# A change to a kernel

A Trainium2 kernel in raw Bass. Each change is traced through the code before it is run; then its result is given, and at the end why.

## The inputs

From the reference program:

~~~python
D_MODEL = 1024
BATCH = 1
SEQ = 128
DEPTH = 2
DEC_BATCH = 1
DEC_SEQ = 512
PAST_LEN = 128
GRID_W = 64
HEAD_DIM = 64
A_HEADS = 8
A_KV_HEADS = 2
WINDOW = 128
ATTN_BLOCK = 128
B_HEADS = 4
CONV_W = 5
GDN_CHUNK = 64
C_HEADS = 4
HGRN_CHUNK = 64
D_A = A_HEADS * HEAD_DIM
D_KV = A_KV_HEADS * HEAD_DIM
D_B = B_HEADS * HEAD_DIM
D_C = C_HEADS * HEAD_DIM
D_MIX = D_A + D_B + D_C
D_IN = (D_A + 2 * D_KV) + (4 * D_B + 4 * B_HEADS) + 5 * D_C
D_FF = 2816
N_EXPERTS = 8
TOP_K = 2
EXPERT_FF = 1024
ROPE_THETA = 10000.0
NORM_EPS = 1e-5
MASK_VALUE = -1e30
TINY = 1e-30
F32 = jnp.float32
kernel_name = 'hybrid_flow_backbone_step'
~~~

The reference program's inputs, by name, type and shape:

~~~text
x_prompt: float32 [1, 128, 1024]
x_sample: float32 [1, 512, 1024]
cache_k: float32 [1, 2, 128, 2, 64]
cache_v: float32 [1, 2, 128, 2, 64]
state_gdn: float32 [1, 2, 2, 4, 64, 64]
state_hgrn: float32 [1, 2, 2, 4, 64, 64]
c: float32 [1, 1024]
c_ctx: float32 [1024]
w_mod: float32 [2, 1024, 6144]
b_mod: float32 [2, 6144]
w_in: float32 [2, 1024, 3088]
conv_w: float32 [2, 5, 768]
attn_sink: float32 [2, 8]
gdn_a_log: float32 [2, 2, 4]
gdn_dt_bias: float32 [2, 2, 4]
gdn_norm_w: float32 [2, 64]
hgrn_lb: float32 [2, 2, 256]
hgrn_norm_w: float32 [2, 64]
w_out: float32 [2, 1024, 1024]
ln_g: float32 [2, 2, 1024]
ln_b: float32 [2, 2, 1024]
ffn_w1: float32 [1, 1024, 2816]
ffn_w3: float32 [1, 1024, 2816]
ffn_w2: float32 [1, 2816, 1024]
moe_router: float32 [1, 1024, 8]
moe_router_b: float32 [1, 8]
moe_w1: float32 [1, 8, 1024, 1024]
moe_w3: float32 [1, 8, 1024, 1024]
moe_w2: float32 [1, 8, 1024, 1024]
~~~

## The kernel

This version passes the check below. Parts that the changes do not touch are left out, as marked.

~~~python
from contextlib import ExitStack
import numpy as np
import concourse.bass as bass
from concourse import mybir
ALU = mybir.AluOpType
ACT = mybir.ActivationFunctionType
F32 = mybir.dt.float32
F16 = mybir.dt.float16
AX_X = mybir.AxisListType.X
P = 128
D = 1024
KT = D // P
LAT = 512
CTX = 128
NT = LAT + CTX
TT = NT // P
DEPTH = 2
HD = 64
D_IN = 3088
D_FF = 2816
NE = 8
EFF = 1024
CONV = 5
PADW = NT + 6
CVW = NT + 2
SLAB = 256
LEV = 7
SLOTS = 4
ALPHA = (2.0 * DEPTH) ** 0.25
ATT_SCALE = HD ** -0.5
WS = 1024.0
IWS = 1.0 / WS
OFF_BA, OFF_F, OFF_I, OFF_QC, OFF_GC, OFF_GB, OFF_B, OFF_KV = 1792, 1808, 2320, 2576, 2832, 1536, 768, 512
_WIDTH = [("ident", P), ("mean", 1), ("blk", P), ("rot", P), ("hg", 2 * 8 * P),
          ("mk", 2 * 8 * P), ("rev", 2 * P), ("am", 5 * P), ("tie", 64), ("cos", LAT), ("sin", LAT)]
CONST_AT = {}
# ... lines 37 to 40 left out
NCONST = _at
NRES = CONST_AT["cos"][0]
def constant_table():
    t = np.zeros((P, NCONST), np.float32)
    def put(name, a):
        o, w = CONST_AT[name]
        t[:, o:o + w] = np.asarray(a, np.float32).reshape(P, w)
# ... lines 48 to 66 left out
    mk = np.zeros((P, 8, P))
    for lev in range(LEV):
        s = 1 << lev
        mid = (b // (2 * s)) * 2 * s + s - 1
        right = (b % (2 * s)) >= s
        hg[:, lev] = np.where(right, (a > mid) & (a <= b), (a > b) & (a <= mid))
        mk[:, lev] = (a // (2 * s) == b // (2 * s)) & ((a % (2 * s)) < s) & right
    hg[:, 7] = a <= b
    mk[:, 7] = a == b
    put("hg", np.stack([hg, hg[::-1, :, ::-1]], 1))
    put("mk", np.stack([mk, mk[::-1, :, ::-1]], 1))
    put("rev", np.stack([a > b, a < b], 1))
    zero = np.zeros((P, P))
    before = np.where(b >= a, 0.0, -1e30)
    after = np.where(b <= a, 0.0, -1e30)
    put("am", np.stack([zero, before, zero, after, zero], 1))
    e = np.arange(8)
    put("tie", np.broadcast_to((e[None, :] < e[:, None]).reshape(1, 64), (P, 64)))
    return t
def chunk(d, n):
    return 4 if n == 4 else (n if d == 0 else 3 - n)
def cv_col(c):
    return c * P + (2 if c == 4 else 0)
def mod_pieces(x):
    return (2 * x, 2 * x + 1)
def mod_piece(i):
    return (0, i + 8) if i < 16 else (1, i - 16)
def mod_job(x):
    if x.startswith("*mp"):
        l, i = mod_piece(int(x[3:]))
        return f"{l}.mp{i}"
    l, i = mod_piece(4 * int(x[3:]))
    return f"{l}.mt{i // 4}"
def psum_plan():
# ... lines 101 to 104 left out
    for l in range(DEPTH):
# ... lines 106 to 116 left out
                if l == 0 and x % 2 == 0:
                    j.append("*mt" + str(x // 2 - 1))
        j += [f"l2{t}" for t in range(4)] + [f"kv{t}" for t in range(TT)] + ["gate"]
        for n in range(5):
            j += [f"grow{n}", f"brow{n}", f"G{n}", f"KQ{n}"]
            for v in range(LEV):
                j += [f"W{n}_{v}"] + ([f"T{n}__{v}"] if 0 < v < LEV - 1 else []) + ([f"TT{n}_{v}"] if v else [])
            j += [f"uw{n}", f"vn{n}", f"gs{n}"]
        for n in range(5):
            j += [f"hk{n}"]
            for x in range(5):
                if x < 4:
                    j.append(f"E{n}_{x}")
                if x >= 1:
                    j += [f"P{n}_{x - 1}_0", f"P{n}_{x - 1}_1"]
            j += [f"hs{n}"]
        j += [f"rs{t}" for t in range(4)] + [f"wo{m}" for m in range(KT)] + ["mean1", "var1"]
# ... lines 134 to 144 left out
        for l, at in loops.items():
# ... lines 146 to 169 left out
        for l, at in loops.items():
# ... lines 171 to 182 left out
def release(l, what):
    if what.startswith("wo"):
        return f"{l}.wo{2 * int(what[2]) + 1}"
    return f"{l}." + {"qa0": "q1", "qa1": "q3", "kv": "va", "b0": "b1", "b1": "b3", "b2": "b5",
                      "gb": "gb1", "ba": "ba", "f0": "f0b", "f1": "f1b", "i": "ib", "qc": "qc1", "gc": "gc1"}[what]
def backbone_kernel(nc, x_prompt, x_sample, cache_k, cache_v, state_gdn, state_hgrn, c, c_ctx, w_mod, b_mod, w_in,
# ... lines 189 to 191 left out
    PS, PS_BASE = psum_plan()
    WP, WP_BASE, WNAMES, SPLIT, SPLIT_BASE = weight_plan()
    SLABS = [D_FF // SLAB, NE * EFF // SLAB]
    A_BASE = [0, 2 * SLABS[0]]
    ES = EFF // SLAB
    ctx = ExitStack()
    with ctx:
        def sb(name, shape):
            return ctx.enter_context(nc.sbuf_tensor(name, shape, F32))
        def sem(name):
            return ctx.enter_context(nc.semaphore(name))
# ... lines 203 to 205 left out
        arena = sb("arena", [P, KT * NT + 5 * NT])
        extra = sb("extra", [P, 2560])
        wbuf = sb("wbuf", [P, 3, 2048])
        PADN, CVN = 6 * PADW, 6 * CVW
# ... lines 210 to 217 left out
        SG = sb("SG", [P, 4, P])
        SH = sb("SH", [P, 4, P])
# ... lines 220 to 231 left out
        modrow = sb("modrow", [P, 1024])
        wr16 = sb("wr16", [P, KT * NE])
        ps = ctx.enter_context(nc.psum_tensor("ps", [P, SLOTS, 1024], F32))
        def mem(t, at, *shape):
            v = t[:, at:at + int(np.prod(shape))]
            if len(shape) == 2:
                return v.rearrange("p (a b) -> p a b", a=shape[0])
            if len(shape) == 3:
                return v.rearrange("p (a b c) -> p a b c", a=shape[0], b=shape[1])
            return v
        def cst(name, *shape):
            o, w = CONST_AT[name]
            return mem(const, o, *(shape + (w // int(np.prod(shape)),)))
        def parts(v, *shape):
            h = v.bitcast(F16)
            n = int(np.prod(shape))
            return [h[:, i * n:(i + 1) * n].rearrange("p (a b) -> p a b", a=shape[0]) for i in range(2)]
# ... lines 249 to 254 left out
        hg, mk, rev = cst("hg", 2, 8), cst("mk", 2, 8), cst("rev", 2)
# ... lines 256 to 259 left out
        kd = mem(mix, 2 * TT * 256, 8, HD)
        qg = mem(mix, 2 * TT * 256 + 512, 4, P)
        cv = mem(mix, PADN, 6, CVW)
# ... lines 263 to 277 left out
        SPLIT_IN = [mem(arena, 2048 * i, 2048) for i in range(2)]
        SPLIT_OUT = [mem(mix, 2048 * i, 2048) for i in range(2)]
        FFN_AT = PADN + CVN + 6 * NT + TT * 768 - 3 * 2048
        SPLIT_FFN = [mem(mix, FFN_AT + 2048 * i, 2048) for i in range(3)]
        assert rt + 815 <= FFN_AT
        o2 = parts(mem(arena, 3200, KT * NT), KT, NT)
        cosT, sinT = mem(arena, 4096, LAT), mem(arena, 4096 + LAT, LAT)
        rtmp = mem(extra, 0, LAT)
        yacc = mem(arena, 0, KT, NT)
        xin = mem(arena, 0, TT, D)
        qk = mem(arena, KT * NT, 5, NT)
        a_s = [mem(arena, 1024 * i, 2, 512) for i in range(2)]
        a_pT = [mem(arena, 2048 + 1024 * i, 2, 512) for i in range(2)]
        lf2 = mem(arena, 0, TT * 512)
        sqb = mem(arena, 0, 4, CVW)
        rsb = [mem(arena, 4 * CVW + CVW * i, CVW) for i in range(2)]
        osq = mem(arena, 0, 4, NT)
        orb = [mem(arena, 4 * NT, NT), mem(extra, 0, NT)]
        EG, DM, LT, T_, Tt, Wb, AT = [mem(arena, 1024 * i, 8, P) for i in range(7)]
        vb = mem(arena, 7168, 8, HD)
        kbg = mem(arena, 7680, 8, HD)
        CS = [mem(extra, 1024 * i, 8, P) for i in range(2)]
        vnew = mem(extra, 2048, 8, HD)
        Eb = [mem(arena, 1024 * i, 8, P) for i in range(2)]
        QE = [mem(arena, 2048 + 896 * i, 7, P) for i in range(2)]
        KE = [mem(arena, 3840 + 896 * i, 7, P) for i in range(2)]
        PM = mem(arena, 5632, 8, P)
        AH = mem(arena, 6656, 8, P)
        QB = mem(arena, 7680, 4, P)
        KK = mem(extra, 0, 2, 256)
        KTt = mem(extra, 512, 4, P)
        KD = mem(extra, 1024, 2, 256)
        RV = mem(extra, 1536, 2, 256)
        lbrow = mem(extra, 0, 2, 512)
        rows = mem(extra, 1024, 3, P)
        LA, BETA, ZA, SP, BG, EGL, GC, EGC = (gates[:, i] for i in range(8))
# ... lines 314 to 325 left out
        OUTS = 16 * 6
        block = ctx.enter_context(nc.Block())
        class Lane:
            def __init__(self, eng, chain):
                self.eng, self.chain, self.made, self.took = eng, chain, {}, {}
            def do(self, ins, to=None):
                s = to or self.chain
                self.made[s] = self.made.get(s, 0) + 1
                ins.then_inc(sg[s], 1)
                self.eng.wait_ge(sg[s], self.made[s])
            def need(self, s, n=1):
                self.took[s] = self.took.get(s, 0) + n
                self.eng.wait_ge(sg[s], self.took[s])
            def full(self, job):
                slot, turn = PS[job]
                self.eng.wait_ge(ps_full[slot], turn + 1)
                return ps[:, slot]
            def free(self, ins, job):
                slot, turn = PS[job]
                ins.then_inc(ps_free[slot], 1)
                self.eng.wait_ge(ps_free[slot], turn + 1)
            def done(self, job):
                slot, turn = PS[job]
                self.eng.wait_ge(ps_free[slot], turn + 1)
        def wpiece(slot, n=256):
            return wbuf[:, slot, 0:8 * n].rearrange("p (k n) -> p k n", k=KT)
        IN_PIECES = ["qa0", "qa1", "kv", "b0", "b1", "b2", "gb", "ba", "f0", "f1", "i", "qc", "gc"]
        OUT_PIECES = ["wo0", "wo1", "wo2", "wo3"]
        def split_of(what):
            if what in IN_PIECES:
                i = IN_PIECES.index(what)
                return SPLIT_IN[i % 2], (16 if what == "ba" else 256), (IN_PIECES[i - 2] if i >= 2 else None)
            i = OUT_PIECES.index(what)
            return SPLIT_OUT[i % 2], 256, (OUT_PIECES[i - 2] if i >= 2 else None)
        def split_parts(what):
            region, n, _ = split_of(what)
            return parts(region[:, 0:KT * n], KT, n)
        def heads_of(state, f):
            return state.rearrange("d (r f) k v -> f k (d r) v", f=2)[f]
        def diag(S, f):
            return S[f * HD:(f + 1) * HD, :, f * HD:(f + 1) * HD]
        def per_half(v, f):
            return v[:, 4 * f:4 * f + 4].rearrange("p (d r) i -> p d r i", d=2)
        def per_dir(v, d):
            return v.rearrange("p (f e r) i -> p f e r i", f=2, e=2)[:, :, d]
        def gate_of(v, d, c):
            return v[:, d, 4 * c:4 * c + 4].rearrange("p (r f) -> p f r", r=2)
        def last_row(d):
            return P - 1 if d == 0 else 0
        xo = [(x_sample, t * P) for t in range(4)] + [(x_prompt, 0)]
        yo = [(y_sample, t * P) for t in range(4)] + [(y_prompt, 0)]
        groups = ((0, 0, LAT), (1, LAT, NT))
        def window(n):
            if n == 4:
                return None, 0, P, LAT, None
            if n == 0:
                return 2 * P, 0, 3 * P, 0, 2 * P
            return 0, P, (4 if n < 3 else 3) * P, (n - 1) * P, 0
        units = [(n, t) for n in range(5) for t in range(4)]
        @block.sync
        def _(sp):
# ... lines 387 to 391 left out
            def freed(slot):
                if last[slot] is None:
                    return
                l, what = last[slot]
                if what == "ffn":
                    sp.wait_ge(sg["w_lo"], SPLIT_BASE[l] + 3 * (SLABS[l] - 1) + slot + 1)
                elif what.startswith("mod"):
                    bank, turn = PS[f"{l}.mp{what[3:]}"]
                    sp.wait_ge(ps_full[bank], turn + 1)
                else:
                    sp.wait_ge(sg["w_lo"], SPLIT[f"{l}.{what}"] + 1)
# ... lines 403 to 408 left out
                def cols(w, off, n):
                    return w[l].rearrange("(k p) n -> p k n", p=P)[:, :, off:off + n]
# ... lines 411 to 430 left out
            def slab(l, w1, w3, w2, i):
                for slot, src, dst in ((0, w1, wpiece(0)), (1, w3, wpiece(1)),
                                       (2, w2, wbuf[:, 2, :].rearrange("p (t n) -> p t n", t=2))):
                    sp.wait_ge(sg["w_lo"], i * 3 + (SPLIT_BASE[l] + slot - 2))
                    sp.dma_start(dst, src).then_inc(w_full[slot], 64)
# ... lines 436 to 463 left out
            L = Lane(sp, None)
# ... lines 465 to 471 left out
        def _(pool):
            L = Lane(pool, "pool_chain")
# ... lines 474 to 479 left out
            def lower(l, what):
                L.need("w_hi")
                _, n, _ = split_of(what)
                L.do(g.tensor_tensor(split_parts(what)[1], wpiece(WP[f"{l}.{what}"][0], n), split_parts(what)[0],
                                     ALU.subtract), "w_lo")
            for l in range(DEPTH):
# ... lines 486 to 488 left out
                if l:
                    pool.wait_ge(sg["out_done"], OUTS * l)
                pool.dma_start(mem(arena, 4096, 2 * LAT), table[:, NRES:NCONST]).then_inc(sg["rope_in"], 16)
                pool.dma_start(cachek[:, :], cache_k[0, l].rearrange("t g d -> t (g d)")).then_inc(sg["cache_in"], 16)
                pool.dma_start(cachev[:, :], cache_v[0, l].rearrange("t g d -> t (g d)")).then_inc(sg["cache_in"], 16)
# ... lines 494 to 506 left out
                for n in range(5):
                    if n:
                        L.done(f"{l}.gs{n - 1}")
                    for d in range(2):
                        cc = chunk(d, n)
                        for dst, src, sc in ((vb, vtok, BETA), (kbg, ktok, BG), (kd, ktok, EGL)):
                            L.do(g.tensor_tensor(per_dir(dst, d), src[:, cc].rearrange("p (r f j) -> p f r j", r=2, f=2),
                                                 gate_of(sc, d, cc).unsqueeze(3).broadcast_to([P, 2, 2, HD]), ALU.mult))
                    L.need("eg_ready")
                    for f in range(2):
                        r0, r1 = f * HD, (f + 1) * HD
                        for d in range(2):
                            cc = cv_col(chunk(d, n))
                            L.do(g.tensor_tensor(qg[r0:r1, 2 * d:2 * d + 2, :], cv[r0:r1, 0:2, cc:cc + P],
                                                 EG[r0:r1, f * 4 + 2 * d:f * 4 + 2 * d + 2, :], ALU.mult),
                                 "vk_ready" if f and d else None)
                    L.done(f"{l}.G{n}")
                    for v in range(LEV):
                        if v == 2:
                            L.need("t_ready")
                        if v > 2:
                            L.done(f"{l}.TT{n}_{v - 2}")
                        for f in range(2):
                            L.do(g.tensor_tensor(per_half(CS[v % 2], f), per_half(LT, f),
                                                 mk[:, :, v].unsqueeze(2).broadcast_to([P, 2, 2, P]), ALU.mult),
                                 "cs_ready" if f else None)
                L.done(f"{l}.gs4")
                for n in range(5):
                    L.done(f"{l}.hk{n}")
                    L.do(g.tensor_tensor(KD, KK, RV, ALU.mult), "kd_ready")
                    for x in range(4):
                        L.done(f"{l}.E{n}_{x}")
                        if x >= 2:
                            L.done(f"{l}.P{n}_{x - 2}_1")
                        L.do(g.tensor_tensor(KE[x % 2], Eb[x % 2][:, 0:7, :],
                                             KTt[:, x].unsqueeze(1).broadcast_to([P, 7, P]), ALU.mult), "ke_ready")
                    L.done(f"{l}.hs{n}")
                for S, dst in ((SG, new_sg), (SH, new_sh)):
                    for f in range(2):
                        pool.dma_start(heads_of(dst[0, l], f), diag(S, f)).then_inc(sg["out_done"], 16)
# ... lines 547 to 552 left out
                def slab(i, e, i0):
                    for j in range(3):
                        pool.wait_ge(sg["w_hi"], i * 3 + (sbase + j + 1 + 3 * i0))
                        v = parts(SPLIT_FFN[j], KT, 256)
                        g.tensor_tensor(v[1], wpiece(j), v[0], ALU.subtract).then_inc(sg["w_lo"], 1)
                    if l % 2:
                        for t in range(2):
                            pool.wait_ge(ps_free[t], i * 3 + (base[t] + 1 + 3 * i0))
                            g.tensor_tensor(gbuf[:, t], gbuf[:, t], combB[:, e], ALU.mult).then_inc(sg["g_comb"], 1)
                    for t in range(2):
                        pool.wait_ge(sg["a_hi"], i * 2 + (A_BASE[l] + t + 1 + 2 * i0))
                        g.tensor_tensor(a2[1][:, t], gbuf[:, t], a2[0][:, t], ALU.subtract).then_inc(sg["a_lo"], 1)
                for e in range(NE if l % 2 else 1):
                    with pool.Fori(0, ES if l % 2 else SLABS[0]) as s:
# ... lines 567 to 570 left out
        def _(act):
            L = Lane(act, "act_chain")
            a = nc.scalar
            def copy(dst, src, job=None, scale=1.0):
                ins = a.activation(dst, src, ACT.Copy, scale=scale)
                L.free(ins, job) if job else L.do(ins)
            def upper(l, what):
                slot, turn = WP[f"{l}.{what}"]
                _, n, before = split_of(what)
                act.wait_ge(w_full[slot], 64 * (turn + 1))
                L.do(a.activation(wpiece(slot, n), wpiece(slot, n), ACT.Copy, scale=WS))
                if before:
                    L.full(release(l, before))
                L.do(a.activation(split_parts(what)[0], wpiece(slot, n), ACT.Copy), "w_hi")
            def upper_h(l, shift, scale, each):
                for k in range(KT):
                    if each:
                        L.need("x_ready")
                    for g_, a0, a1 in groups:
                        L.do(a.activation(h2[0][:, k, a0:a1], xT[:, k, a0:a1], ACT.Identity,
                                          scale=modT[:, l, scale + k, g_:g_ + 1], bias=modT[:, l, shift + k, g_:g_ + 1]),
                             "hi_ready" if g_ else None)
            def mod_row(l, i):
                j = f"{l}.mp{i}"
                copy(modrow[0:2, (i % 4) * 256:(i % 4 + 1) * 256], L.full(j)[0:2, 0:256], j)
# ... lines 596 to 625 left out
            for l in range(DEPTH):
                J = lambda name: f"{l}.{name}"
# ... lines 628 to 665 left out
                def exps(x):
                    n, t = units[x]
                    w = window(n)[2]
                    sm = small[:, x % 2]
                    L.need("sm_in")
                    for f in range(2):
                        L.do(a.activation(a_s[x % 2][:, f, 0:w], a_s[x % 2][:, f, 0:w], ACT.Exp, bias=sm[:, 2 + f:3 + f],
                                          accum_out=sm[:, 4 + f:5 + f]))
                    L.do(a.activation(sm[:, 6:8], sm[:, 6:8], ACT.Exp), "sm_exp")
# ... lines 675 to 700 left out
                for t in range(TT):
                    s = L.full(J(f"kv{t}"))
                    copy(ktok[:, t, :], s[:, 0:256])
                    copy(vtok[:, t, :], s[:, 256:512], J(f"kv{t}"))
                s = L.full(J("gate"))[:, 0:80].rearrange("p (d k n) -> p d k n", d=2, k=2)
                L.do(a.activation(EGC, s[:, :, 0], ACT.Exp))
                L.do(a.activation(EGL, s[:, :, 1], ACT.Exp), "v_exp")
                for n in range(5):
                    if n:
                        L.done(J(f"gs{n - 1}"))
                    s = L.full(J(f"grow{n}"))
                    L.do(a.activation(EG, s.rearrange("p (m i) -> p m i", m=8), ACT.Exp), "eg_ready")
                    L.need("dm_in")
                    L.do(a.activation(DM, DM, ACT.Exp), "dm_exp")
                    for v in range(1, LEV):
                        j = J(f"W{n}_{v}")
                        copy(Wb, L.full(j).rearrange("p (m i) -> p m i", m=8), j)
                    s = L.full(J(f"uw{n}"))
                    copy(u_b, s[:, 0:512].rearrange("p (m i) -> p m i", m=8))
                    copy(wT_b, s[:, 512:1024].rearrange("p (m i) -> p m i", m=4), J(f"uw{n}"))
                L.done(J("gs4"))
                for n in range(5):
                    if n:
# ... lines 724 to 727 left out
                    s = L.full(J(f"hk{n}"))
                    copy(KTt, s[:, 0:512].rearrange("p (m i) -> p m i", m=4))
                    L.free(a.activation(RV, s[:, 512:1024].rearrange("p (m i) -> p m i", m=2), ACT.Exp), J(f"hk{n}"))
                    for x in range(4):
                        if x >= 2:
                            L.done(J(f"P{n}_{x - 2}_1"))
                        j = J(f"E{n}_{x}")
                        L.free(a.activation(Eb[x % 2], L.full(j).rearrange("p (m i) -> p m i", m=8), ACT.Exp), j)
# ... lines 736 to 749 left out
                def norm(i):
                    L.done(J(f"mean{i}"))
                    L.do(a.activation(hT[:, :, :], xT[:, :, :], ACT.Square), "sq_ready")
                    j = J(f"var{i}")
                    L.free(a.activation(rstd, L.full(j)[:, 0:NT], ACT.Ln, bias=eps[:, 0:1]), j)
                    L.do(a.activation(rstd, rstd, ACT.Exp, scale=-0.5), "rstd_ready")
# ... lines 756 to 814 left out
        def _(dve):
            L = Lane(dve, "dve_chain")
            v_ = nc.vector
            def tt(o, x, y, op, to=None, job=None):
                ins = v_.tensor_tensor(o, x, y, op)
                L.free(ins, job) if job else L.do(ins, to)
            def ts(o, x, s1, op0, s2=None, op1=ALU.bypass, to=None, job=None):
                ins = v_.tensor_scalar(o, x, s1, s2, op0, op1)
                L.free(ins, job) if job else L.do(ins, to)
            def stt(o, x, s, y, op0, op1, to=None, job=None):
                ins = v_.scalar_tensor_tensor(out=o, in0=x, scalar=s, in1=y, op0=op0, op1=op1)
                L.free(ins, job) if job else L.do(ins, to)
# ... lines 827 to 838 left out
            def modulate(l, shift, scale):
                for k in range(KT):
                    for g, a0, a1 in groups:
                        ts(htmp[:, a0:a1], xT[:, k, a0:a1], modT[:, l, scale + k, g:g + 1], ALU.mult,
                           modT[:, l, shift + k, g:g + 1], ALU.add)
                    L.need("hi_ready")
                    tt(h2[1][:, k, :], htmp, h2[0][:, k, :], ALU.subtract, to="h_ready")
                ts(xT[:, :, :], xT[:, :, :], ALPHA, ALU.mult)
            def norm(l, i):
                j = f"{l}.mean{i}"
                tt(xT[:, :, :], xT[:, :, :], L.full(j)[:, 0:NT].unsqueeze(1).broadcast_to([P, KT, NT]), ALU.subtract, job=j)
                L.need("rstd_ready")
                tt(xT[:, :, :], xT[:, :, :], rstd.unsqueeze(1).broadcast_to([P, KT, NT]), ALU.mult)
                for k in range(KT):
                    at = P + (l * 2 + i - 1) * KT + k
                    ts(xT[:, k, :], xT[:, k, :], par[:, at:at + 1], ALU.mult, par[:, 32 + at:33 + at], ALU.add,
                       to="xn_ready" if (l, i) == (DEPTH - 1, 2) else "x_ready")
            def mod_chunk(l, c):
                j = f"{l}.mt{c}"
                M = modT[:, l, 8 * c:8 * c + 8, :]
                s = L.full(j)[:, 0:16].rearrange("p (t g) -> p t g", g=2)
                b = par[:, 48 * l + 8 * c:48 * l + 8 * c + 8].unsqueeze(2).broadcast_to([P, 8, 2])
                tt(M, s, b, ALU.add, job=j)
                if c % 3 == 1:
                    ts(M, M, 1.0, ALU.add, to="mod_ready" if (l, c) == (0, 1) else None)
                if c % 3 == 2:
                    ts(M, M, IWS, ALU.mult)
            mod_chunk(0, 0)
            mod_chunk(0, 1)
            for l in range(DEPTH):
                J = lambda name: f"{l}.{name}"
# ... lines 870 to 905 left out
                def divide(x):
                    w = window(units[x][0])[2]
                    sm, S = small[:, x % 2], a_s[x % 2]
                    L.need("sm_exp")
                    tt(sm[:, 8:10], sm[:, 4:6], sm[:, 6:8], ALU.add)
                    L.do(v_.reciprocal(sm[:, 10:12], sm[:, 8:10]))
                    for f in range(2):
                        ts(S[:, f, 0:w], S[:, f, 0:w], sm[:, 10 + f:11 + f], ALU.mult, to="prob_ready" if f else None)
# ... lines 914 to 935 left out
                def by_head(v):
                    return v[:, l * 8:l * 8 + 8].rearrange("p (d h) -> p d h", d=2).unsqueeze(2).broadcast_to([P, 2, TT, 4])
                def four(v):
                    return v.rearrange("p d (t h) -> p d t h", t=TT)
# ... lines 940 to 956 left out
                tt(BG, BETA, EGC, ALU.mult, to="g_ready")
                def update(S, slot, weight, job, n, tile):
                    for d in range(2):
                        cc = chunk(d, n) * P
                        tt(hT[:, tile:tile + 2, cc:cc + P], hT[:, tile:tile + 2, cc:cc + P],
                           slot[:, d * 256:d * 256 + 256].rearrange("p (r i) -> p r i", r=2), ALU.add)
                    if n == 3:
                        L.free(v_.memset(S[:, :, :], 0.0), job)
                        return
                    for f in range(2):
                        r0, r1 = f * HD, (f + 1) * HD
                        for x in range(4):
                            stt(S[r0:r1, x, r0:r1], S[r0:r1, x, r0:r1], weight(f, x)[r0:r1],
                                slot[r0:r1, 512 + x * HD:512 + (x + 1) * HD], ALU.mult, ALU.add,
                                job=job if (f, x) == (1, 3) else None)
                L.need("o_zero")
                for n in range(5):
                    s = L.full(J(f"grow{n}")).rearrange("p (m i) -> p m i", m=8)
                    L.need("eg_ready")
                    for d in range(2):
                        gg = gate_of(GC, d, chunk(d, n)).unsqueeze(3).broadcast_to([P, 2, 2, P])
                        tt(per_dir(DM, d), per_dir(s, d), gg, ALU.subtract, job=J(f"grow{n}") if d else None)
                    ts(DM, DM, 0.0, ALU.min, to="dm_in")
                    L.need("dm_exp")
                    for f in range(2):
                        tt(per_half(DM, f), per_half(DM, f), inc.unsqueeze(2).broadcast_to([P, 2, 2, P]), ALU.mult)
                    eight = lambda j: L.full(J(j)).rearrange("p (m i) -> p m i", m=8)
                    tt(LT, DM, eight(f"brow{n}"), ALU.mult, job=J(f"brow{n}"))
                    tt(LT, LT, eight(f"G{n}"), ALU.mult, job=J(f"G{n}"))
                    tt(AT, DM, eight(f"KQ{n}"), ALU.mult, job=J(f"KQ{n}"))
                    idb = ident.unsqueeze(1).broadcast_to([P, 8, P])
                    tt(T_, idb, eight(f"W{n}_0"), ALU.subtract, job=J(f"W{n}_0"))
                    tt(Tt, idb, CS[0], ALU.subtract, to="t_ready")
                    for v in range(1, LEV):
                        if v < LEV - 1:
                            tt(T_, T_, eight(f"T{n}__{v}"), ALU.subtract, job=J(f"T{n}__{v}"))
                        tt(Tt, Tt, eight(f"TT{n}_{v}"), ALU.subtract, job=J(f"TT{n}_{v}"))
                    L.done(J(f"uw{n}"))
                    s = L.full(J(f"vn{n}"))
                    tt(vnew, u_b, s[:, 0:512].rearrange("p (m i) -> p m i", m=8), ALU.subtract, job=J(f"vn{n}"))
                    update(SG, L.full(J(f"gs{n}")), lambda f, x: EG[:, f * 4 + x, last_row(x // 2):last_row(x // 2) + 1],
                           J(f"gs{n}"), n, 4)
                for n in range(5):
                    L.need("kk_exp")
                    ts(KK, KK, -1.0, ALU.mult, 1.0, ALU.add, to="kk_ready")
                    def weigh_q(x):
                        d, r = divmod(x, 2)
                        cc = chunk(d, n) * P
                        L.done(J(f"E{n}_{x}"))
                        q = qc[:, r, cc:cc + P]
                        tt(QE[x % 2], Eb[x % 2][:, 0:7, :], q.unsqueeze(1).broadcast_to([P, 7, P]), ALU.mult)
                        tt(QB[:, x], Eb[x % 2][:, 7, :], q, ALU.mult)
                        L.do(v_.tensor_copy(ebl[:, x:x + 1], Eb[x % 2][:, 7, last_row(d):last_row(d) + 1]), "qe_ready")
                    weigh_q(0)
                    for x in range(4):
# ... lines 1012 to 1066 left out
        def _(pe):
            L = Lane(pe, None)
            mm_, tr_ = nc.tensor.matmul, nc.tensor.transpose
            def open_(job):
                slot, turn = PS[job]
                if turn:
                    pe.wait_ge(ps_free[slot], turn)
                return ps[:, slot]
            def close(ins, job):
                ins.then_inc(ps_full[PS[job][0]], 1)
            def piece(name):
                slot, turn = WP[name]
                pe.wait_ge(w_full[slot], 64 * (turn + 1))
                return wpiece(slot)
            def mm(o, w, x, first=True, last=True):
                return mm_(o, w, x, start=first, stop=last, skip_group_check=True)
            def wide(s, w, x, first, last):
                mm(s[:, 0:LAT], w, x[:, 0:LAT], first, last)
                return mm(s[:, LAT:NT], w, x[:, LAT:NT], first, last)
            def split_piece(l, what):
                pe.wait_ge(sg["w_lo"], SPLIT[f"{l}.{what}"] + 1)
                return split_parts(what)
            def three(s, w, x, first, last):
                wide(s, w[0], x[0], first, False)
                wide(s, w[0], x[1], False, False)
                return wide(s, w[1], x[0], False, last)
            def project(l, what, job, lo, x, arriving=False):
                w = split_piece(l, what)
                s = open_(job)
                for k in range(KT):
                    if arriving:
                        L.need("h_ready")
                    ins = three(s, [v[:, k, lo:lo + P] for v in w], [v[:, k] for v in x], k == 0, k == KT - 1)
                close(ins, job)
            cvec = siluc[:, :].rearrange("p (g k) -> p k g", g=2)
            def mod_piece_job(l, i):
                w = piece(f"{l}.mod{i}")
                s = open_(f"{l}.mp{i}")
                for k in range(KT):
                    ins = mm(s[0:2, 0:256], cvec[:, k], w[:, k], k == 0, k == KT - 1)
                close(ins, f"{l}.mp{i}")
            def mod_turn(l, c):
                s = open_(f"{l}.mt{c}")
                L.done(f"{l}.mp{4 * c + 3}")
                for k in range(KT):
                    ins = tr_(s[:, 2 * k:2 * k + 2], modrow[0:2, k * P:(k + 1) * P], ident[0:2, 0:2])
                close(ins, f"{l}.mt{c}")
# ... lines 1114 to 1129 left out
            for l in range(DEPTH):
                J = lambda name: f"{l}.{name}"
# ... lines 1132 to 1135 left out
                def tokens(job, w, cols, tiles):
                    s = open_(job)
                    lo, hi = cols
                    n = hi - lo
                    for i, t in enumerate(tiles):
                        for k in range(KT):
                            for a_, b_ in ((0, 0), (0, 1), (1, 0)):
                                ins = mm(s[:, i * n:(i + 1) * n], h2[a_][:, k, t * P:(t + 1) * P], w[b_][:, k, lo:hi],
                                         k + a_ + b_ == 0, (k, a_) == (KT - 1, 1))
                    close(ins, job)
# ... lines 1146 to 1170 left out
                def score(x):
                    n, t = units[x]
                    cache_at, band_at, w, tok, _ = window(n)
                    s = open_(J(f"S{n}_{t}"))
                    for f in range(2):
                        r0, r1 = f * HD, (f + 1) * HD
                        q = qk[r0:r1, t, n * P:(n + 1) * P]
                        band = w - (P if cache_at is not None else 0)
                        ins = mm(s[:, f * 512 + band_at:f * 512 + band_at + band], q, qk[r0:r1, 4, tok:tok + band])
                        if cache_at is not None:
                            ins = mm(s[:, f * 512 + cache_at:f * 512 + cache_at + P], q, cachekT[r0:r1, :])
                    close(ins, J(f"S{n}_{t}"))
# ... lines 1183 to 1216 left out
                for t in range(TT):
                    s = open_(J(f"kv{t}"))
                    cc = cv_col(t)
                    for i in range(4):
                        ins = tr_(s[:, i * P:(i + 1) * P], cv[:, 2 + i, cc:cc + P], ident)
                    close(ins, J(f"kv{t}"))
                L.need("la_ready")
# ... lines 1224 to 1226 left out
                    ins = mm(s[:, d * 40 + 20:d * 40 + 40], rev[:, d], LA[:, d])
                close(ins, J("gate"))
                if l == 0:
                    pe.wait_ge(sg["state_in"], 64)
                else:
                    pe.wait_ge(sg["state_in"], 128)
                problems = [(f, d, r) for f in range(2) for d in range(2) for r in range(2)]
                L.done(J("gate"))
                for n in range(5):
                    def gate_row(v, d, r, f):
                        at = 4 * chunk(d, n) + 2 * r + f
                        return v[:, d, at:at + 1].broadcast_to([P, P])
                    def at(m):
                        return slice(m * P, (m + 1) * P)
                    s = open_(J(f"grow{n}"))
                    for m, (f, d, r) in enumerate(problems):
                        ins = mm(s[:, at(m)], gate_row(LA, d, r, f), inc[:, d])
                    close(ins, J(f"grow{n}"))
                    s = open_(J(f"brow{n}"))
                    for m, (f, d, r) in enumerate(problems):
                        ins = mm(s[:, at(m)], gate_row(BETA, d, r, f), ident)
                    close(ins, J(f"brow{n}"))
                    for job, first_tile in ((J(f"G{n}"), 2), (J(f"KQ{n}"), 0)):
                        s = open_(job)
                        for m, (f, d, r) in enumerate(problems):
                            cc = cv_col(chunk(d, n))
                            r0, r1 = f * HD, (f + 1) * HD
                            ins = mm(s[:, at(m)], cv[r0:r1, 2 + r, cc:cc + P], cv[r0:r1, first_tile + r, cc:cc + P])
                        close(ins, job)
                    L.need("cs_ready")
                    s = open_(J(f"W{n}_0"))
                    for m in range(8):
                        ins = mm(s[:, at(m)], CS[0][:, m], ident)
                    close(ins, J(f"W{n}_0"))
                    for v in range(1, LEV):
                        L.need("cs_ready")
                        if v == 1:
                            L.need("t_ready")
                        else:
                            L.done(J(f"TT{n}_{v - 1}"))
                        s = open_(J(f"W{n}_{v}"))
                        for m in range(8):
                            ins = mm(s[:, at(m)], CS[v % 2][:, m], T_[:, m])
                        close(ins, J(f"W{n}_{v}"))
                        L.done(J(f"W{n}_{v}"))
                        if v < LEV - 1:
                            s = open_(J(f"T{n}__{v}"))
                            for m in range(8):
                                ins = mm(s[:, at(m)], Tt[:, m], Wb[:, m])
                            close(ins, J(f"T{n}__{v}"))
                        s = open_(J(f"TT{n}_{v}"))
                        for m in range(8):
                            ins = mm(s[:, at(m)], Wb[:, m], Tt[:, m])
                        close(ins, J(f"TT{n}_{v}"))
                    L.need("vk_ready")
                    L.done(J(f"TT{n}_{LEV - 1}"))
                    s = open_(J(f"uw{n}"))
                    for m, (f, d, r) in enumerate(problems):
                        mm(s[:, m * HD:(m + 1) * HD], Tt[:, m], vb[:, m])
                        x = 2 * d + r
                        ins = mm(s[f * HD:(f + 1) * HD, 512 + x * P:512 + (x + 1) * P], kbg[:, m], Tt[:, m])
                    close(ins, J(f"uw{n}"))
                    L.done(J(f"uw{n}"))
                    s = open_(J(f"vn{n}"))
                    if n:
                        L.done(J(f"gs{n - 1}"))
                    for x in range(4):
                        for f in range(2):
                            m = f * 4 + x
                            ins = mm(s[:, m * HD:(m + 1) * HD], wT_b[:, x], SG[:, x, f * HD:(f + 1) * HD])
                    close(ins, J(f"vn{n}"))
                    L.done(J(f"vn{n}"))
                    L.done(J(f"KQ{n}"))
                    s = open_(J(f"gs{n}"))
                    for x in range(4):
                        mm(s[:, at(x)], SG[:, x], qg[:, x], True, False)
                        for f in range(2):
                            mm(s[f * HD:(f + 1) * HD, at(x)], vnew[:, f * 4 + x], AT[:, f * 4 + x], False, True)
                    for x in range(4):
                        for f in range(2):
                            ins = mm(s[f * HD:(f + 1) * HD, 512 + x * HD:512 + (x + 1) * HD], kd[:, f * 4 + x],
                                     vnew[:, f * 4 + x])
                    close(ins, J(f"gs{n}"))
                for n in range(5):
                    L.need("kk_ready")
                    s = open_(J(f"hk{n}"))
                    for x in range(4):
                        tr_(s[:, x * P:(x + 1) * P], KK[:, x // 2, (x % 2) * P:(x % 2 + 1) * P], ident)
# ... lines 1315 to 1317 left out
                    def exponents(x):
                        d, r = divmod(x, 2)
                        s = open_(J(f"E{n}_{x}"))
                        for b in range(2):
                            ins = mm(s[:, b * 512:(b + 1) * 512], lf[:, chunk(d, n), x * P:(x + 1) * P], hg[:, d, 4 * b:4 * b + 4])
                        close(ins, J(f"E{n}_{x}"))
# ... lines 1324 to 1365 left out
                def over_features(job, x):
                    s = open_(job)
                    for k in range(KT):
                        ins = wide(s, mean, x[:, k], k == 0, k == KT - 1)
                    close(ins, job)
# ... lines 1371 to 1403 left out
                    def down(m, t):
                        return three(ps[:, m % 4], [v[:, t, m * P:(m + 1) * P] for v in w2], [v[:, t] for v in a2],
                                     t == 0, t == 1)
# ... lines 1407 to 1434 left out
PAR_DMAS = 16
_INS = ["x_prompt", "x_sample", "cache_k", "cache_v", "state_gdn", "state_hgrn", "c", "c_ctx", "w_mod", "b_mod", "w_in",
        "conv_w", "attn_sink", "gdn_a_log", "gdn_dt_bias", "gdn_norm_w", "hgrn_lb", "hgrn_norm_w", "w_out", "ln_g", "ln_b",
        "ffn_w1", "ffn_w3", "ffn_w2", "moe_router", "moe_router_b", "moe_w1", "moe_w3", "moe_w2"]
_OUTS = [(1, CTX, D), (1, LAT, D), (1, DEPTH, CTX, 2, HD), (1, DEPTH, CTX, 2, HD), (1, DEPTH, 2, 4, HD, HD),
         (1, DEPTH, 2, 4, HD, HD)]
def kernel(**inputs):
# ... lines 1442 to 1445 left out
    for name in _INS + ["table"]:
        a = np.ascontiguousarray(constant_table() if name == "table" else inputs[name])
        arrays[f"in_{name}"] = a
        args.append(nc.dram_tensor(f"in_{name}", a.shape, mybir.dt.from_np(a.dtype), kind="ExternalInput").ap())
    for i, shape in enumerate(_OUTS):
        args.append(nc.dram_tensor(f"out_{i}", shape, F32, kind="ExternalOutput").ap())
# ... lines 1452 to 1455 left out
~~~

## The check

Each version is built for the chip and then run in the instruction-level simulator with its race detector on. The run must end, and the outputs must be finite and agree with the reference within bounds. A version can fail by a data race, a semaphore race, a deadlock, NaN or inf, wrong values, a read of memory that it has not written, or a refusal by the build. The simulator fills memory that was never written with NaN and refuses most reads of bytes that still belong to an earlier tile.

## Change 1, to the kernel above

~~~diff
--- before.py
+++ after.py
@@ -85,6 +85,8 @@
     return t
 def chunk(d, n):
     return 4 if n == 4 else (n if d == 0 else 3 - n)
+def problem(f, d, r):
+    return 4 * d + 2 * f + r
 def cv_col(c):
     return c * P + (2 if c == 4 else 0)
 def mod_pieces(x):
@@ -120,7 +122,9 @@
         for n in range(5):
             j += [f"grow{n}", f"brow{n}", f"G{n}", f"KQ{n}"]
             for v in range(LEV):
-                j += [f"W{n}_{v}"] + ([f"T{n}__{v}"] if 0 < v < LEV - 1 else []) + ([f"TT{n}_{v}"] if v else [])
+                j += [f"W{n}_{v}_{d}" for d in range(2)] if v else [f"W{n}_0"]
+                for d in range(2 if v else 0):
+                    j += ([f"T{n}_{v}_{d}"] if v < LEV - 1 else []) + [f"TT{n}_{v}_{d}"]
             j += [f"uw{n}", f"vn{n}", f"gs{n}"]
         for n in range(5):
             j += [f"hk{n}"]
@@ -293,7 +297,8 @@
         rsb = [mem(arena, 4 * CVW + CVW * i, CVW) for i in range(2)]
         osq = mem(arena, 0, 4, NT)
         orb = [mem(arena, 4 * NT, NT), mem(extra, 0, NT)]
-        EG, DM, LT, T_, Tt, Wb, AT = [mem(arena, 1024 * i, 8, P) for i in range(7)]
+        EG, DM, LT, T_, Tt, Wb0, AT = [mem(arena, 1024 * i, 8, P) for i in range(7)]
+        Wb = [Wb0, mem(modrow, 0, 8, P)]
         vb = mem(arena, 7168, 8, HD)
         kbg = mem(arena, 7680, 8, HD)
         CS = [mem(extra, 1024 * i, 8, P) for i in range(2)]
@@ -365,9 +370,13 @@
         def diag(S, f):
             return S[f * HD:(f + 1) * HD, :, f * HD:(f + 1) * HD]
         def per_half(v, f):
-            return v[:, 4 * f:4 * f + 4].rearrange("p (d r) i -> p d r i", d=2)
+            return v.rearrange("p (d g r) i -> p d g r i", d=2, g=2)[:, :, f]
+        def blocks(v, d, lev, side):
+            return v[:, 4 * d:4 * d + 4].rearrange("p m (b h s) -> p (m b) h s", h=2, s=1 << lev)[:, :, side ^ d]
+        def packed(s, lev):
+            return s[:, 0:256].rearrange("p (b s) -> p b s", s=1 << lev)
         def per_dir(v, d):
-            return v.rearrange("p (f e r) i -> p f e r i", f=2, e=2)[:, :, d]
+            return v[:, 4 * d:4 * d + 4].rearrange("p (f r) i -> p f r i", f=2)
         def gate_of(v, d, c):
             return v[:, d, 4 * c:4 * c + 4].rearrange("p (r f) -> p f r", r=2)
         def last_row(d):
@@ -518,18 +527,20 @@
                         for d in range(2):
                             cc = cv_col(chunk(d, n))
                             L.do(g.tensor_tensor(qg[r0:r1, 2 * d:2 * d + 2, :], cv[r0:r1, 0:2, cc:cc + P],
-                                                 EG[r0:r1, f * 4 + 2 * d:f * 4 + 2 * d + 2, :], ALU.mult),
+                                                 EG[r0:r1, problem(f, d, 0):problem(f, d, 0) + 2, :], ALU.mult),
                                  "vk_ready" if f and d else None)
                     L.done(f"{l}.G{n}")
                     for v in range(LEV):
                         if v == 2:
                             L.need("t_ready")
                         if v > 2:
-                            L.done(f"{l}.TT{n}_{v - 2}")
-                        for f in range(2):
-                            L.do(g.tensor_tensor(per_half(CS[v % 2], f), per_half(LT, f),
-                                                 mk[:, :, v].unsqueeze(2).broadcast_to([P, 2, 2, P]), ALU.mult),
-                                 "cs_ready" if f else None)
+                            L.done(f"{l}.TT{n}_{v - 2}_1")
+                        if v:
+                            L.do(g.memset(Wb[v % 2], 0.0))
+                        for d in range(2):
+                            L.do(g.tensor_tensor(CS[v % 2][:, 4 * d:4 * d + 4], LT[:, 4 * d:4 * d + 4],
+                                                 mk[:, d, v].unsqueeze(1).broadcast_to([P, 4, P]), ALU.mult),
+                                 "cs_ready" if d else None)
                 L.done(f"{l}.gs4")
                 for n in range(5):
                     L.done(f"{l}.hk{n}")
@@ -713,8 +724,9 @@
                     L.need("dm_in")
                     L.do(a.activation(DM, DM, ACT.Exp), "dm_exp")
                     for v in range(1, LEV):
-                        j = J(f"W{n}_{v}")
-                        copy(Wb, L.full(j).rearrange("p (m i) -> p m i", m=8), j)
+                        for d in range(2):
+                            j = J(f"W{n}_{v}_{d}")
+                            copy(blocks(Wb[v % 2], d, v, 0), packed(L.full(j), v), j)
                     s = L.full(J(f"uw{n}"))
                     copy(u_b, s[:, 0:512].rearrange("p (m i) -> p m i", m=8))
                     copy(wT_b, s[:, 512:1024].rearrange("p (m i) -> p m i", m=4), J(f"uw{n}"))
@@ -988,13 +1000,14 @@
                     tt(T_, idb, eight(f"W{n}_0"), ALU.subtract, job=J(f"W{n}_0"))
                     tt(Tt, idb, CS[0], ALU.subtract, to="t_ready")
                     for v in range(1, LEV):
-                        if v < LEV - 1:
-                            tt(T_, T_, eight(f"T{n}__{v}"), ALU.subtract, job=J(f"T{n}__{v}"))
-                        tt(Tt, Tt, eight(f"TT{n}_{v}"), ALU.subtract, job=J(f"TT{n}_{v}"))
+                        for d in range(2):
+                            for M, side, j in ([(T_, 0, J(f"T{n}_{v}_{d}"))] if v < LEV - 1 else []) + [(Tt, 1, J(f"TT{n}_{v}_{d}"))]:
+                                V = blocks(M, d, v, side)
+                                tt(V, V, packed(L.full(j), v), ALU.subtract, job=j)
                     L.done(J(f"uw{n}"))
                     s = L.full(J(f"vn{n}"))
                     tt(vnew, u_b, s[:, 0:512].rearrange("p (m i) -> p m i", m=8), ALU.subtract, job=J(f"vn{n}"))
-                    update(SG, L.full(J(f"gs{n}")), lambda f, x: EG[:, f * 4 + x, last_row(x // 2):last_row(x // 2) + 1],
+                    update(SG, L.full(J(f"gs{n}")), lambda f, x: EG[:, problem(f, x // 2, x % 2), last_row(x // 2):last_row(x // 2) + 1],
                            J(f"gs{n}"), n, 4)
                 for n in range(5):
                     L.need("kk_exp")
@@ -1230,8 +1243,15 @@
                     pe.wait_ge(sg["state_in"], 64)
                 else:
                     pe.wait_ge(sg["state_in"], 128)
-                problems = [(f, d, r) for f in range(2) for d in range(2) for r in range(2)]
+                problems = [(f, d, r) for d in range(2) for f in range(2) for r in range(2)]
                 L.done(J("gate"))
+                def merge(s, w, x, d, lev, side):
+                    for i in range(4):
+                        m = 4 * d + i
+                        n_ = 1 << lev
+                        ins = mm(s[:, i * 64:(i + 1) * 64].rearrange("p (b s) -> p b s", s=n_), w[:, m],
+                                 x[:, m].rearrange("p (b h s) -> p b h s", h=2, s=n_)[:, :, side ^ d])
+                    return ins
                 for n in range(5):
                     def gate_row(v, d, r, f):
                         at = 4 * chunk(d, n) + 2 * r + f
@@ -1260,26 +1280,24 @@
                     close(ins, J(f"W{n}_0"))
                     for v in range(1, LEV):
                         L.need("cs_ready")
-                        if v == 1:
-                            L.need("t_ready")
-                        else:
-                            L.done(J(f"TT{n}_{v - 1}"))
-                        s = open_(J(f"W{n}_{v}"))
-                        for m in range(8):
-                            ins = mm(s[:, at(m)], CS[v % 2][:, m], T_[:, m])
-                        close(ins, J(f"W{n}_{v}"))
-                        L.done(J(f"W{n}_{v}"))
-                        if v < LEV - 1:
-                            s = open_(J(f"T{n}__{v}"))
-                            for m in range(8):
-                                ins = mm(s[:, at(m)], Tt[:, m], Wb[:, m])
-                            close(ins, J(f"T{n}__{v}"))
-                        s = open_(J(f"TT{n}_{v}"))
-                        for m in range(8):
-                            ins = mm(s[:, at(m)], Wb[:, m], Tt[:, m])
-                        close(ins, J(f"TT{n}_{v}"))
+                        for d in range(2):
+                            if v > 1:
+                                L.done(J(f"T{n}_{v - 1}_{d}"))
+                            elif d == 0:
+                                L.need("t_ready")
+                            s = open_(J(f"W{n}_{v}_{d}"))
+                            close(merge(s, CS[v % 2], T_, d, v, 0), J(f"W{n}_{v}_{d}"))
+                        for d in range(2):
+                            L.done(J(f"W{n}_{v}_{d}"))
+                            if v > 1:
+                                L.done(J(f"TT{n}_{v - 1}_{d}"))
+                            if v < LEV - 1:
+                                s = open_(J(f"T{n}_{v}_{d}"))
+                                close(merge(s, Tt, Wb[v % 2], d, v, 0), J(f"T{n}_{v}_{d}"))
+                            s = open_(J(f"TT{n}_{v}_{d}"))
+                            close(merge(s, Wb[v % 2], Tt, d, v, 1), J(f"TT{n}_{v}_{d}"))
                     L.need("vk_ready")
-                    L.done(J(f"TT{n}_{LEV - 1}"))
+                    L.done(J(f"TT{n}_{LEV - 1}_1"))
                     s = open_(J(f"uw{n}"))
                     for m, (f, d, r) in enumerate(problems):
                         mm(s[:, m * HD:(m + 1) * HD], Tt[:, m], vb[:, m])
@@ -1292,7 +1310,7 @@
                         L.done(J(f"gs{n - 1}"))
                     for x in range(4):
                         for f in range(2):
-                            m = f * 4 + x
+                            m = problem(f, x // 2, x % 2)
                             ins = mm(s[:, m * HD:(m + 1) * HD], wT_b[:, x], SG[:, x, f * HD:(f + 1) * HD])
                     close(ins, J(f"vn{n}"))
                     L.done(J(f"vn{n}"))
@@ -1301,11 +1319,11 @@
                     for x in range(4):
                         mm(s[:, at(x)], SG[:, x], qg[:, x], True, False)
                         for f in range(2):
-                            mm(s[f * HD:(f + 1) * HD, at(x)], vnew[:, f * 4 + x], AT[:, f * 4 + x], False, True)
+                            mm(s[f * HD:(f + 1) * HD, at(x)], vnew[:, problem(f, x // 2, x % 2)], AT[:, problem(f, x // 2, x % 2)], False, True)
                     for x in range(4):
                         for f in range(2):
-                            ins = mm(s[f * HD:(f + 1) * HD, 512 + x * HD:512 + (x + 1) * HD], kd[:, f * 4 + x],
-                                     vnew[:, f * 4 + x])
+                            ins = mm(s[f * HD:(f + 1) * HD, 512 + x * HD:512 + (x + 1) * HD], kd[:, problem(f, x // 2, x % 2)],
+                                     vnew[:, problem(f, x // 2, x % 2)])
                     close(ins, J(f"gs{n}"))
                 for n in range(5):
                     L.need("kk_ready")
~~~

### Trace

1. The diff, in order.
- `problem(f,d,r)=4*d+2*f+r` is new.
- `psum_plan` gets W, T and TT jobs split by d.
- `Wb` becomes two buffers: arena 5120..6144 and `modrow` 0..1024.
- `per_half` and `per_dir` are re-indexed; `blocks` and `packed` are new.
- Pool: the `qg` index, a memset of `Wb[v % 2]`, and the CS mask written per d.
- ACT copies W through strided views. DVE subtracts halves in place. The `update` index changes.
- PE: the `problems` order, `merge`, a new wait set, and the vn and gs indices.

2. Does every user of the eight-way axis move to the new order? `problems` iterates d, f, r, so m=4d+2f+r, which equals `problem`. `per_dir(v,d)` is `v[:,4d:4d+4]` as (f r), and `gate_of` gives [P,f,r], so vb, kbg, kd and DM agree. `per_half` takes g=f out of (d g r), giving [P,2,2,128] against `inc` [P,2,1,P]. For f=1, d=0, r=1, m=3: grow, brow, G, KQ, vb, kbg, u_b, vn, AT, kd and EG all use 3. `wT_b` and SG remain on x=2d+r, and `problem(f,x//2,x%2)` turns x=1, f=1 into 3. The uw job writes wT at x with f=0 on partitions 0..63 and f=1 on 64..127, which are different quadrants. The axis is consistent in the printed lines.

3. Are the views the same shape and order? Level 1 has s=2: `merge` writes 64 columns as b=32, s=2 from `x[:,m]` as (32,2,2) with h=side^d. Four matmuls fill columns 0..256. `packed` reads 128 blocks of 2; `blocks` has (m b)=4*32=128 blocks of 2. Level 3: s=8, 8 blocks per m, 32 in all. Level 6: s=64, b=1, 4 blocks of 64. In `(m b)` the b stride 2s times its count 64/s is 128, the m stride, so the merge is one regular step. Operands are at most partition plus two dims. Output lies in one bank, fp32, with no reach past 256 columns, and every byte read was written.

4. Do the halves hold all nonzero terms? `mk` for d=0 has row a in the left half and column b in the right. `mm` gives w.T @ x, so W=CS^T T: rows right, columns left, since T is block diagonal of size s before level v. Side 0 is right. T·W has left columns, again side 0 for `T_`. W^T·Tt is its transpose, with columns on the right, side 1. For d=1 both axes are reversed, hence `side ^ d`. The untouched columns would only have had zero subtracted. In Wb the other half must be zero, as it is the stationary operand of TT and all its columns enter as rows of the result; the memset supplies this.

5. Is the memset ordered before the copies? Pool runs `L.do(g.memset(...))`, which waits on its own completion, then the two masks; the second raises `cs_ready`. PE takes one `cs_ready` per v, counts unchanged at 7 per n. ACT copies only after `L.full(W{n}_{v}_0)`, which PE closes after that need. So memset, cs_ready, W, copy is a chain, for v=1 through 6.

6. Can the memset hit a live Wb? At v=3 it clears Wb[1], last read by T1 and TT1; Pool waited for `TT{n}_1_1`, the last PE job of that level, freed by DVE after `ps_full`. The Trainium skill's TensorE page says matmuls start and complete in program order, so the d=0 reads are over too. v=6 clears Wb[0] after TT4_1. v=1 of the next n clears Wb[1], last used at v=5, behind `L.done(gs{n-1})`. v=2 clears Wb[0], last used at v=6, behind the same wait. CS[v%2] is covered likewise: W_{v-2} precedes TT_{v-2}_1, and CS[0] at v=2 is behind `t_ready`, raised after DVE read CS[0] and W0 was consumed.

7. Does `modrow` still hold module rows? ACT fills partitions 0..1 in `mod_row` and PE transposes read them. The printed mt entries are appended in the layer-0 attention phase, ahead of `gate` and `grow0`. Forty pieces across twenty units cover both layers through `mod_piece`. The line placing mt9 is left out in part. Pool's first memset follows `L.done("0.G0")`; PE completed all earlier transposes before G0, and the ACT writes preceded those transposes. In layer 1 no printed line writes module rows. The memset covers all 128 partitions and 1024 columns, so nothing unwritten is read.

8. PE waits at v. v=1: `t_ready` taken once at d=0, matching DVE's one increment. v=2: W2_0 waits for T1_0, W2_1 for T1_1. v=6 waits for T5_d, which exists because 5 < 6. T_v_d waits for W_v_d copied and TT_{v-1}_d subtracted, so both Wb and Tt are current for its m range. At v=6 only TT6_0 and TT6_1 follow. uw reads all of Tt after TT6_1; DVE frees TT6_0 before it and waits after each free.

9. Can DVE write `T_` or `Tt` under a PE read? T_v_0 is full only after W_v_0, W_v_1 and itself complete, so `T_` is idle. TT_v_0 updates Tt m 0..3 while PE may be running T_v_1 on m 4..7: disjoint. ACT may copy W_v_1 into m 4..7 while PE reads m 0..3. Same separation.

10. Deadlock over slots? Plan order W0,W1,T0,TT0,T1,TT1 equals PE's order; DVE takes T0,TT0,T1,TT1 and ACT W0,W1. None of these consumers waits on a later PE job. Pool at v > 2 waits only on TT_{v-2}_1, issued before PE needs cs_ready of v; at v=2 it waits on `t_ready`. Slot assignment and the FFN loop bases sit in left-out lines of psum_plan. Jobs grow from 18 to 35 per n, 85 per layer, so slot phase shifts by one; the printed loop wait uses a per-slot `base[t]`, which follows counts. Different slots belong to different banks, so no bank is shared by two open jobs.

11. Builder legality: GpSimd memset targets SBUF; PSUM reads are by ACT and DVE only, with one PSUM tensor input in each DVE subtraction. Output and in0 share start partition 0. `M` and `j` in the DVE loop shadow nothing printed that is used later.

12. Weighing: no fault followed. The riskiest new access is the Pool memset and ACT copy into `modrow` as Wb[1]; `L.done(f"{l}.G{n}")` and `L.done(f"{l}.TT{n}_{v - 2}_1")` close it. Remaining doubt lies in the unseen plan alignment. The forecast is a pass.

Verdict before the run: it passes the check (chance of passing: 84 in 100).

### Result

The version failed with a data race.

~~~text
PsumBankConflict: PSUM bank conflict (core 0): PE WRITE(ps) and the earlier PE WRITE(ps) both use PSUM bank 4, partitions 0-31, and nothing orders them: the earlier instruction is PE instruction #2308 and engine PE is only synchronized with PE instructions through #2290. PSUM collision: two Tensor Engine matmuls from different row tiles (stationary operands at SBUF partitions 0 and 64, tiling mode 64x128) write the same PSUM bank quadrant (partitions 0-127 and 0-127) without ordering. The PE array runs different row tiles of one tiling mode concurrently; on trn2 this is NRT error 1004 (PSUM_COLLISION) at 4 or more fp32 columns per matmul and silently wrong sums at 1-2 columns.
Prior Instruction I-10606 :  PE Matmult out=[dt.float32@ps_set+2176:[[4096, 128], [1, 128]]] in=[dt.float32@mix_set+5802:[[15408, 64], [1, 128]], dt.float32@mix_set+5802:[[15408, 64], [1, 128]]] start_tensor_calc=True stop_tensor_calc=True tile_size=(64, 128) tile_position=(0, 0) 
Current Instruction I-10607 :  PE Matmult out=[dt.float32@ps_set+2304:[[4096, 128], [1, 128]]] in=[dt.float32@mix_set+991272:[[15408, 64], [1, 128]], dt.float32@mix_set+991272:[[15408, 64], [1, 128]]] start_tensor_calc=True stop_tensor_calc=True tile_size=(64, 128) tile_position=(64, 0) 
~~~

## Trying a fix

The message names two PE matmuls into PSUM bank 4: the prior writes ps column 2176 with row tile (0, 0), the current writes column 2304 with row tile (64, 0). Slot 2 starts at 2048, so these are `at(1)` and `at(2)`. Only the G and KQ jobs slice 64-row operands `cv[r0:r1, ...]` by f over `at(m)`. With the old order f=0 filled the first bank and f=1 the second. The changed `problems` makes m=1 an f=0 problem and m=2 an f=1 problem, both below column 512 of the slot. A repair can keep each f in its own bank; queue order does not separate row tiles. Placing G and KQ at `4 * f + 2 * d + r`, and reading them back through `per_half`, keeps the new SBUF order. The other printed jobs over `problems` contract 128 rows.

~~~diff
--- before.py
+++ after.py
@@ -995,6 +995,9 @@
                     eight = lambda j: L.full(J(j)).rearrange("p (m i) -> p m i", m=8)
                     tt(LT, DM, eight(f"brow{n}"), ALU.mult, job=J(f"brow{n}"))
-                    tt(LT, LT, eight(f"G{n}"), ALU.mult, job=J(f"G{n}"))
-                    tt(AT, DM, eight(f"KQ{n}"), ALU.mult, job=J(f"KQ{n}"))
+                    for dst, src, name in ((LT, LT, f"G{n}"), (AT, DM, f"KQ{n}")):
+                        for f in range(2):
+                            tt(per_half(dst, f), per_half(src, f),
+                               eight(name)[:, 4 * f:4 * f + 4].rearrange("p (d r) i -> p d r i", d=2),
+                               ALU.mult, job=J(name) if f else None)
                     idb = ident.unsqueeze(1).broadcast_to([P, 8, P])
                     tt(T_, idb, eight(f"W{n}_0"), ALU.subtract, job=J(f"W{n}_0"))
@@ -1272,5 +1275,5 @@
                             cc = cv_col(chunk(d, n))
                             r0, r1 = f * HD, (f + 1) * HD
-                            ins = mm(s[:, at(m)], cv[r0:r1, 2 + r, cc:cc + P], cv[r0:r1, first_tile + r, cc:cc + P])
+                            ins = mm(s[:, at(4 * f + 2 * d + r)], cv[r0:r1, 2 + r, cc:cc + P], cv[r0:r1, first_tile + r, cc:cc + P])
                         close(ins, job)
                     L.need("cs_ready")
~~~

Each G and KQ slot now holds f=0 in its first bank and f=1 in its second, so no bank meets two row tiles. DVE reads [P, 2, 2, 128] halves of PSUM into the matching `per_half` views and frees each job once, after f=1, so slot counts stay. No space is added. The remaining risk is a fault hidden by this one, likely in the left-out slot plan or in `modrow` reuse. A pass is the likelier outcome. Chance of passing: 82 in 100.

The patched version passed the check.

The pass confirms that the bank conflict is gone and that no second fault stood behind it in the simulator; the patched version was not run on a chip. The patch cures the fault and keeps the change's SBUF order. It gives up two single DVE multiplies per n, now four half-width ones, each waiting on the last. A wait in PE for the earlier row tile's matmuls to complete, before the other row tile writes their bank, would also order them.

## Why change 1 failed

What decides is the pair of row tile and bank: matmuls of one tiling mode whose stationary operands start at partitions 0 and 64 may run at once, so they must not write the same 32-partition quadrant of one bank unordered. Here every G and KQ output covers all 128 partitions, so sharing a bank is enough. The rule stands in the message and in the Trainium skill's PSUM page, which measured error 1004 on trn2 at four or more columns, so the fault is real on the chip and not only in the simulator. Before the change, f outermost in `problems` gave each row tile its own bank.

The trace in hindsight. Step 2 stopped short, though its index claims hold. It ran the new order through "grow, brow, G, KQ" and ended "The axis is consistent in the printed lines", checking only which index each reader uses. It did not ask which bank index m lands in, nor from which partitions the stationary operand starts. Step 10 looked at banks only between jobs: "no bank is shared by two open jobs". The collision lies within one job. Step 6's quoted rule, that matmuls start and complete in program order, does not protect writes from different row tiles into one bank.

The printed code showed it: `r0, r1 = f * HD, (f + 1) * HD` slices the contraction side of `cv`, and `ps` has 1024 fp32 per slot, two banks of four problems each. `score`, which slices its operands in the same way, keeps each f at `f * 512`.

Step 12 inherited the gap: it found no fault and called the memset and copy into `modrow` the riskiest new access. The counts in step 10 are correct: 18 to 35 merge jobs per n, 85 more per layer.

To carry over. When a change reorders the problems packed in a PSUM slot, list for each matmul the stationary operand's start partition and the tiling mode beside its output bank and output partitions: different row tiles of one tiling mode, such as those at partitions 0 and 64, must not write the same 32-partition quadrant of one bank unordered, even within a single job.
